# A change to a kernel

A Trainium2 kernel in raw Bass. Each change is traced through the code before it is run; then its result is given, and at the end why.

## The inputs

From the reference program:

~~~python
D_MODEL = 1024
BATCH = 1
SEQ = 256
DEPTH = 2
CHUNK = 64
Q_BLOCK = 128
NORM_EPS = 1e-6
DA_HEADS = 4
DA_HEAD_DIM = 64
DA_V_DIM = 2 * DA_HEAD_DIM
DA_WIDTH = DA_HEADS * DA_V_DIM
ROT_DIM = DA_HEAD_DIM // 4
ROPE_THETA = 500000.0
SSM_GROUP = 16
SSM_GROUPS = 16
SSM_WIDTH = SSM_GROUP * SSM_GROUPS
SSM_STATE = 64
RW_HEADS = 4
RW_HEAD_DIM = 64
RW_WIDTH = RW_HEADS * RW_HEAD_DIM
RW_DECAY_RANK = 32
RW_AAA_RANK = 32
RW_GATE_RANK = 64
RW_LN_EPS = 64e-5
MIX_WIDTH = DA_WIDTH + SSM_WIDTH + RW_WIDTH
DA_COLS = 3 * DA_WIDTH
RW_COLS = 3 * RW_WIDTH + RW_DECAY_RANK + RW_AAA_RANK + RW_GATE_RANK
IN_COLS = DA_COLS + SSM_WIDTH + RW_COLS
PEER_HEADS = 8
N_KEYS = 128
N_EXPERTS = N_KEYS * N_KEYS
PEER_KEY_DIM = 128
PEER_TOPK = 16
PEER_TOKEN_BLOCK = 128
kernel_name = 'hybrid_diffattn_s5_rwkv7_peer'
~~~

The reference program's inputs, by name, type and shape:

~~~text
x: float32 [1, 256, 1024]
positions: int32 [1, 256]
norm_mix: float32 [2, 1024]
w_in: float32 [2, 1024, 2688]
da_q_norm: float32 [2, 4, 2, 64]
da_k_norm: float32 [2, 4, 2, 64]
da_lambda: float32 [2, 4, 64]
da_subln: float32 [2, 128]
ssm_lambda_re: float32 [2, 16, 64]
ssm_lambda_im: float32 [2, 16, 64]
ssm_b_re: float32 [2, 16, 64, 16]
ssm_b_im: float32 [2, 16, 64, 16]
ssm_c_re: float32 [2, 16, 16, 64]
ssm_c_im: float32 [2, 16, 16, 64]
ssm_d: float32 [2, 16, 16]
ssm_log_dt: float32 [2, 16]
ssm_w_glu: float32 [2, 256, 256]
ssm_b_glu: float32 [2, 256]
ssm_out_norm: float32 [2, 256]
rw_mu: float32 [2, 896]
rw_decay_up: float32 [2, 32, 256]
rw_decay_w0: float32 [2, 256]
rw_aaa_up: float32 [2, 32, 256]
rw_aaa_a0: float32 [2, 256]
rw_gate_up: float32 [2, 64, 256]
rw_k_k: float32 [2, 256]
rw_k_a: float32 [2, 256]
rw_r_k: float32 [2, 4, 64]
rw_ln_w: float32 [2, 256]
rw_ln_b: float32 [2, 256]
w_out: float32 [2, 1024, 1024]
norm_ffn: float32 [2, 1024]
peer_w_q: float32 [2, 1024, 2048]
peer_sub_keys: float32 [2, 8, 2, 128, 128]
peer_u: float32 [2, 16384, 1024]
peer_v: float32 [2, 16384, 1024]
~~~

## The kernel

This version passes the check below. Parts that the changes do not touch are left out, as marked.

~~~python
import math
from contextlib import ExitStack
import numpy as np
import concourse.bass as bass
from concourse import mybir
F32 = mybir.dt.float32
I32 = mybir.dt.int32
U32 = mybir.dt.uint32
ALU = mybir.AluOpType
ACT = mybir.ActivationFunctionType
AX = mybir.AxisListType
P = 128
D_MODEL = 1024
SEQ = 256
DEPTH = 2
TILES = SEQ // P
UNITS = DEPTH * TILES
KD = D_MODEL // P
# ... lines 19 to 21 left out
HEADS = 4
HD = 64
# ... lines 24 to 27 left out
PEER_HEADS, NKEYS, TOPK = 8, 128, 16
HM = PEER_HEADS * 2
# ... lines 30 to 39 left out
Q_NAMES = ("q0", "q1", "q2", "q3", "q4", "q5", "q6", "q7")
TOP = ((0,), (1,), (2, 3), (4, 5), (6, 7))
TOP_OF = {hd: g for g, heads in enumerate(TOP) for hd in heads}
TOP_FIRST = {TOPK * heads[0]: g for g, heads in enumerate(TOP)}
# ... lines 44 to 46 left out
DA_COL = [{"da0": 0, "da2": 512, "da4": 1024}] + [{"da0": 1024, "da2": 0, "da4": 512}] * (UNITS - 1)
NARROW = ("bc4", "bc2")
OUT_K = {"out0": 0, "out1": 2, "out2": 4, "out3": 6}
# ... lines 50 to 60 stand in the diff
DIAGS = 8
AHEAD = 4
ORDER = [(0, s) for s in range(LEAD)]
# ... lines 64 to 72 left out
DOTS_AT = {ORDER.index((0, TOPK * b + TOPK - 1)): b for b in range(PEER_HEADS)}
# ... lines 74 to 126 left out
for _n, rows_by in enumerate(ROWS_BY):
# ... lines 128 to 155 left out
        self.sem, self.engine, self.count = sem, engine, 0
    def add(self, instruction):
        instruction.then_inc(self.sem, 1)
        self.count += 1
# ... lines 160 to 162 left out
def build_program(nc, A, out):
    ctx = ExitStack()
    with ctx:
        def sb(name, shape, dt=F32):
            return ctx.enter_context(nc.sbuf_tensor(name, shape, dt))
        def sem(name):
            return ctx.enter_context(nc.semaphore(name))
# ... lines 170 to 174 left out
        q_cm = work[:, 0:2048].rearrange("p (b t) -> p b t", t=P)
# ... lines 176 to 180 left out
        keys_cm = sb("keys_cm", [P, HM, P])
# ... lines 182 to 208 left out
        ident = sb("ident", [P, P])
# ... lines 210 to 212 left out
        eps = sb("eps", [P, 2])
        cum = sb("cum", [P, 2, P + 1])
        state = sb("state", [P, 2, HD])
        state0 = sb("state0", [P, 2, HD])
        rw = {name: sb("rw_" + name, [P, 2, P]) for name in
              ("g", "kk", "a", "al", "bm", "km", "rp", "ep", "em", "eq", "k2", "rk")}
# ... lines 219 to 232 left out
        small_m = sb("small_m", [P, 64])
        small_p = sb("small_p", [P, 32])
        small_a = sb("small_a", [P, 32])
# ... lines 236 to 259 left out
        mT, nT, rbT, rkT = (scratch(512 * i, [HEADS, P]) for i in range(4))
# ... lines 261 to 266 left out
        tok = sb("tok", [P, 3, 2, P])
        rhs = scratch(4608, [HEADS, HD])
        sa = scratch(4864, [HEADS, HD])
# ... lines 270 to 276 left out
        bank_all = ctx.enter_context(nc.psum_tensor("bank", [P, 8, 512], F32))
        bank = [bank_all[:, i, :] for i in range(8)]
        def quad(i):
            return bank[i][:, :].rearrange("p (a t) -> p a t", t=P)
# ... lines 281 to 294 left out
            return 3 if n else 5
        def mask_banks(n):
            return ((2, 3), (4, 5)) if n else ((2, 5), (6, 7))
        def tok_bank(n):
# ... lines 299 to 304 stand in the diff
            r0, k = ROW[name]
            c = r0 + layer * k + i
            return pcol[:, c:c + 1]
# ... lines 308 to 311 left out
        s_early = [sem(f"query{i}_loaded") for i in range(1, PEER_HEADS)]
# ... lines 313 to 315 left out
        chunk_done = sem("chunk_multiplied")
        s_pe, s_act, s_dve, s_pool = sem("pe_own"), sem("act_own"), sem("dve_own"), sem("pool_own")
        st_iota, st_prow, st_pcol, st_ang, st_trig = (sem(f"st_{i}") for i in ("iota", "prow", "pcol", "ang", "trig"))
        st_bd, st_bps, st_done, st_masks, st_cps = (sem(f"st_{i}") for i in ("bd", "bps", "done", "masks", "cps"))
# ... lines 320 to 324 left out
        v_ok, qkT_ps, qT_ok, kT_ok = sem("v_ok"), sem("qkT_ps"), sem("qT_ok"), sem("kT_ok")
        lora_a, lora_in, lora_ps, lora_ok = sem("lora_a"), sem("lora_in"), sem("lora_ps"), sem("lora_ok")
        kk_sq, kk_sd, cum_ok, exps = sem("kk_sq"), sem("kk_sd"), sem("cum_ok"), sem("exps")
# ... lines 328 to 334 stand in the diff
        o_sq_ok, oss_ps, oss_sd, mix_d = (sem(i) for i in ("o_sq_ok", "oss_ps", "oss_sd", "mix_d"))
        x_mid = sem("x_mid")
        f_sd, f_r, f_g, f_h, fT_ps, fT_a, fT_v = (sem(i) for i in ("f_sd", "f_r", "f_g", "f_h", "fT_ps", "fT_a", "fT_v"))
        x_half = sem("x_half")
        key_ps, key_ok = sem("key_ps"), sem("key_ok")
        pq_ok, ps_ps, ps_ok = sem("pq_ok"), sem("ps_ps"), sem("ps_ok")
        bmax_ok, gexp_ok, ids_ok, act_ok, w_ok = (sem(i) for i in ("bmax_ok", "gexp_ok", "ids_ok", "act_ok", "w_ok"))
        s_diag = sem("diag_ready")
        half_done, ffn_done = sem("half_done"), sem("ffn_done")
# ... lines 344 to 349 stand in the diff
        block = ctx.enter_context(nc.Block())
        units = [(n, n // TILES, n % TILES) for n in range(UNITS)]
# ... lines 352 to 373 left out
        def chunk_used(engine, n, name):
            engine.wait_ge(chunk_done, CHUNK_AT[n, name] + 1)
# ... lines 376 to 385 left out
        def _(sp):
            def load(n, name):
                layer, early = n // TILES, (n, name) in EARLY
                if early:
                    i = int(name[1:])
                    slot, loaded = early_slot(n, name), s_early[i - 1]
                else:
                    g = RING_AT[n, name]
                    slot, loaded = wring[:, g % WRING, :], s_w[g % WRING]
                    if g >= WRING:
                        chunk_used(sp, *RPLAN[g - WRING])
                if name == "probs":
                    return
                if name == "keys":
                    dst, src = slot.rearrange("p (a d) -> p a d", d=P), A["peer_sub_keys"][layer].rearrange("h m k d -> k (h m) d")
                elif name in OUT_NAMES:
                    k = OUT_K[name]
                    dst = slot.rearrange("p (k c) -> p k c", c=D_MODEL)
                    src = A["w_out"][layer].rearrange("(k p) n -> p k n", p=P)[:, k:k + 2, :]
                elif name == NARROW[n > 0]:
                    dst = slot[:, 0:KD * P].rearrange("p (k c) -> p k c", c=P)
                    src = A["w_in"][layer].rearrange("(k p) n -> p k n", p=P)[:, :, DA_COLS + 1024:DA_COLS + 1152]
                elif name in DA_NAMES:
                    half_, c0 = int(name[2]) % 2, DA_COL[n][f"da{int(name[2]) // 2 * 2}"]
                    k = 4 * half_
                    dst = slot.rearrange("p (k c) -> p k c", c=512)
                    src = A["w_in"][layer].rearrange("(k p) n -> p k n", p=P)[:, k:k + 4, c0:c0 + 512]
                elif n:
                    i = int(name[-1])
                    table, c0 = (A["peer_w_q"][layer], 512 * (i // 2)) if name in Q_NAMES else (A["w_in"][layer], DA_COLS + 512 * (i // 3))
                    k = 4 * lower_half(name)
                    dst = slot.rearrange("p (k c) -> p k c", c=512)
                    src = table.rearrange("(k p) n -> p k n", p=P)[:, k:k + 4, c0:c0 + 512]
                else:
                    table, c0 = (A["peer_w_q"][layer], 256 * int(name[1])) if name in Q_NAMES else (A["w_in"][layer], DA_COLS + 256 * int(name[2]))
                    dst = slot.rearrange("p (k c) -> p k c", c=256)
                    src = table.rearrange("(k p) n -> p k n", p=P)[:, :, c0:c0 + 256]
                sp.dma_start(dst, src).then_inc(loaded, 16)
            def branch_weights(layer):
                sp.dma_start(lora_w[0:32, :], A["rw_decay_up"][layer]).then_inc(s_late, 16)
                sp.dma_start(lora_w[32:64, :], A["rw_aaa_up"][layer]).then_inc(s_late, 16)
                sp.dma_start(lora_w[64:128, :], A["rw_gate_up"][layer]).then_inc(s_late, 16)
                sp.dma_start(glu_w[:, :, :], A["ssm_w_glu"][layer].rearrange("(k p) n -> p k n", p=P)).then_inc(s_late, 16)
            xv = A["x"][0].rearrange("(t p) d -> t p d", p=P)
            sp.dma_start(x[:, 0, :], xv[0]).then_inc(s_x[0], 16)
            for name, k in VECTORS[0::2]:
                vector(sp, name, k)
            load(0, BC_NAMES[0])
            for n, name in RPLAN[1:]:
                layer = n // TILES
# ... lines 436 to 448 stand in the diff
                if name == (DA_NAMES[4] if n == 0 else BC_NAMES[0]) and n % TILES == 0:
                    if n == 0:
                        sp.dma_start(x[:, 1, :], xv[1]).then_inc(s_x[1], 16)
                    if n:
                        sp.wait_ge(qk_ok, n)
                        sp.wait_ge(f_g, 2 * n)
                        sp.wait_ge(lora_ps, n)
                        sp.wait_ge(glu_ps, n)
                        branch_weights(layer)
                    for j, gain in enumerate(("da_q_norm", "da_k_norm")):
                        src = A[gain][layer].rearrange("h m d -> (h m d)").unsqueeze(0)
                        sp.dma_start(gain_qk[:, j, :], src.broadcast_to([P, 512])).then_inc(s_gain, 16)
                    sp.dma_start(gain_ffn[:, :], A["norm_ffn"][layer:layer + 1, :].broadcast_to([P, D_MODEL])).then_inc(s_gain, 16)
                load(n, name)
            ov = out[0].rearrange("(t p) d -> t p d", p=P)
            for t in range(TILES):
                sp.wait_ge(half_done, UNITS - TILES + t + 1)
                sp.dma_start(ov[t][:, 0:512], x[:, t, 0:512]).then_inc(s_out, 16)
            sp.wait_ge(s_out, 16 * 2 * TILES)
# ... lines 468 to 508 left out
        def _(act):
# ... lines 510 to 516 left out
            def setup_step():
# ... lines 518 to 522 left out
                A_(small[:, 0:1], eps[:, 0:1], ACT.Copy).then_inc(st_step, 1)
                act.wait_ge(st_step, 1)
            def setup_trig():
# ... lines 526 to 530 left out
                A_(small[:, 0:1], eps[:, 0:1], ACT.Copy).then_inc(st_trig, 1)
                act.wait_ge(st_trig, 1)
            def input_map():
                act.wait_ge(st_bps, 1)
                own.add(A_(bT[:, 0:2, :, :].rearrange("p a b c -> p (a b) c"), quad(6), ACT.Copy))
                A_(bT[:, 2:4, :, :].rearrange("p a b c -> p (a b) c"), quad(7), ACT.Copy).then_inc(st_input, 1)
                act.wait_ge(s_act, own.count)
                act.wait_ge(st_input, 1)
            def output_map():
                act.wait_ge(st_fill, 1)
                act.wait_ge(st_cps, 1)
                for a in range(2 * DEPTH):
                    layer, hb_ = a // 2, a % 2
                    for ri in range(2):
                        src = quad(a // 2)[:, 2 * (a % 2) + ri, :].rearrange("p (b q c) -> p b q c", q=2, c=GCH)
                        for q in range(2):
                            ps_ = slice(64 * q, 64 * q + 64)
# ... lines 548 to 550 left out
                A_(small_a[:, 31:32], eps[:, 0:1], ACT.Copy).then_inc(st_done, 1)
                act.wait_ge(st_done, 1)
            def mixing(n, layer, t):
# ... lines 554 to 557 left out
                def decays():
# ... lines 559 to 568 left out
                    A_(small_m[:, 8:9], eps[:, 0:1], ACT.Copy).then_inc(exps, 1)
# ... lines 570 to 628 left out
                def turned_probs(hp):
                    act.wait_ge(aT_ps, 2 * n + hp + 1 if n else 2)
                    aT = probs[:, 1, 2 * hp:2 * hp + 2, 0:kv].rearrange("p a (c t) -> p c a t", t=P)
                    A_(aT, bank[5][:, 0 if n else 256 * hp:2 * kv if n else 256 * hp + 256].rearrange("p (c a t) -> p c a t", a=2, t=P),
                       ACT.Copy).then_inc(aT_ok, 1)
                    act.wait_ge(aT_ok, 2 * n + hp + 1)
                def values():
                    chunk_used(act, n, "da1" if n else "da5")
                    A_(v_tok[:, t, :], bank[v_bank(n)][:, :], ACT.Copy).then_inc(v_ok, 1)
# ... lines 638 to 642 left out
                def o_roots():
                    act.wait_ge(oss_ps, n + 1)
                    A_(normed[:, n % 2, 512:1024], bank[4][:, :], ACT.Sqrt, bias=eps[:, 0:1], scale=1.0 / P).then_inc(oss_sd, 1)
                    act.wait_ge(oss_sd, n + 1)
                def x_length():
                    A_(small_m[:, 1:2], small_m[:, 0:1], ACT.Sqrt, bias=eps[:, 0:1], scale=1.0 / D_MODEL).then_inc(x_sd, 1)
# ... lines 649 to 673 left out
                def product(k):
                    act.wait_ge(pr_ps, NL * n + k)
                    A_(prod[:, :, :], quad(0), ACT.Copy).then_inc(pr_ok, 1)
                    act.wait_ge(pr_ok, NL * n + k)
                def updated(k):
                    act.wait_ge(up_ps, NL * n + k)
                    if k < NL:
                        A_(inv[:, :, :], quad(1), ACT.Copy).then_inc(inv_ok, 1)
                    A_(invT[:, :, :], quad(2), ACT.Copy).then_inc(invT_ok, 1)
                def tokens():
# ... lines 684 to 687 left out
                    A_(tok[:, 2, :, :], quad(tb + 1)[:, 0:2, :], ACT.Copy).then_inc(tok_ok, 1)
                    act.wait_ge(tok_ok, n + 1)
                def solved():
                    act.wait_ge(sa_ps, n + 1)
                    A_(sa[:, :, :], bank[2][:, 0:256].rearrange("p (a t) -> p a t", t=HD), ACT.Copy).then_inc(sa_ok, 1)
                    act.wait_ge(sa_ok, n + 1)
                def deviation():
                    act.wait_ge(var_ps, n + 1)
                    A_(rw["ep"][:, :, :], quad(1)[:, 0:2, :], ACT.Sqrt, bias=eps[:, 1:2], scale=1.0 / HD).then_inc(var_sd, 1)
                    act.wait_ge(var_sd, n + 1)
                def first():
# ... lines 699 to 707 left out
                    A_(raw[:, 0:4, 1:P + 1], quad(2), ACT.Copy).then_inc(raw_ok, 1)
                    s5_fields()
                    chunk_used(act, 0, "bc3")
                    A_(raw[:, 4:8, 1:P + 1], quad(3), ACT.Copy).then_inc(raw_ok, 1)
                    chunk_used(act, 0, "bc4")
                    A_(raw[:, 8:9, 1:P + 1], quad(4)[:, 0:1, :], ACT.Copy).then_inc(raw_ok, 1)
# ... lines 714 to 724 left out
                    product(1)
                    tokens()
                    updated(1)
                    product(2)
                    updated(2)
                    turned_q()
                    product(3)
                    updated(3)
                    softmax(0)
                    product(4)
                    updated(4)
                    softmax(1)
# ... lines 737 to 751 stand in the diff
                if n == 0:
                    first()
                    return
                x_input(act, n)
                own(A_(normed[:, n % 2, :], x[:, t, :], ACT.Square, accum_out=small_m[:, 0:1]))
# ... lines 757 to 762 left out
                A_(raw[:, 0:4, 1:P + 1], bank_all[:, 2:6, 0:P], ACT.Copy).then_inc(raw_ok, 1)
# ... lines 764 to 766 left out
                A_(raw[:, 8:9, 1:P + 1], quad(0)[:, 0:1, :], ACT.Copy).then_inc(raw_ok, 1)
                yield "da0"
                chunk_used(act, n, "bc4")
                A_(raw[:, 4:8, 1:P + 1], bank_all[:, 2:6, 0:P], ACT.Copy).then_inc(raw_ok, 1)
# ... lines 771 to 806 left out
                solved()
# ... lines 808 to 810 left out
            def normed_copied(n):
                act.wait_ge(f_h, n + 1)
                for i in range(2):
                    A_(hb_psum[n][:, i, :], normed[:, n % 2, 512 * i:512 * i + 512], ACT.Copy).then_inc(hb_ok, 1)
            def peer(n, layer, t):
                yield "fT"
                act.wait_ge(fT_ps, 2 * n + 1)
                A_(hb_cm[:, 0:4, :], quad(2), ACT.Copy).then_inc(fT_a, 1)
                act.wait_ge(fT_a, n + 1)
                def key_columns(i):
                    if i < 3:
# ... lines 822 to 845 stand in the diff
                    if g == 0:
                        act.wait_ge(f_r, n + 1)
                    A_(scores[:, 2 * heads[0]:2 * heads[-1] + 2, :], score_bank(n, g)[:, 0:2 * len(heads), :], ACT.Copy,
# ... lines 849 to 854 stand in the diff
                    if g == 0 or g >= LATE_FROM[n]:
                        yield f"exp{g}"
                    act.wait_ge(bmax_ok, NT * n + g + 1)
                    for hd in heads:
                        ins = A_(gate[:, n % 2, TOPK * hd:TOPK * hd + TOPK], best[:, hd, :], ACT.Exp, bias=small_p[:, 16 + hd:17 + hd],
                                 accum_out=small_p[:, 8 + hd:9 + hd])
                        if hd != heads[-1]:
# ... lines 862 to 865 left out
            def gather(n, q0, q1):
                for q in range(q0, q1):
                    r = q + AHEAD
                    if r < ROWS and not ON_DVE[r]:
                        slot, p = ORDER[r][1], PE_ROWS * n + PE_BEFORE[r]
                        act.wait_ge(w_ok, PEER_HEADS * n + slot // TOPK + 1)
                        if p >= DIAGS:
                            act.wait_ge(s_pe_used, p - DIAGS + 1)
                        A_(diag[:, p % DIAGS, :], ident[:, :], ACT.Copy, scale=weight[:, slot:slot + 1]).then_inc(s_diag, 1)
                    if q in DOTS_AT:
                        b = DOTS_AT[q]
                        row_used(act, ROWS * n + q)
                        A_(dots[:, TOPK * b:TOPK * b + TOPK], dots[:, TOPK * b:TOPK * b + TOPK], ACT.Gelu).then_inc(act_ok, 1)
# ... lines 879 to 898 left out
        def _(dve):
            V = nc.vector
            own = Chain(s_dve, dve)
            tt, ts, stt = V.tensor_tensor, V.tensor_scalar, V.scalar_tensor_tensor
            dve.wait_ge(st_iota, 1)
            tt(ident[:], ti[:], pi[:], ALU.is_equal).then_inc(st_masks, 1)
# ... lines 905 to 933 left out
            def setup_angles():
# ... lines 935 to 949 left out
                ts(a1, a1, math.pi / 2, None, ALU.add).then_inc(st_ang, 1)
# ... lines 951 to 969 left out
            def setup_input():
                dve.wait_ge(st_fill, 1)
                dve.wait_ge(st_b, 1)
                for ri in range(2):
                    for q in range(2):
                        ps_ = slice(64 * q, 64 * q + 64)
# ... lines 976 to 983 left out
                for ri, op in ((0, ALU.subtract), (1, ALU.add)):
                    for q in range(2):
                        ps_ = slice(64 * q, 64 * q + 64)
                        dst = bd[ps_, :, ri, :].rearrange("p a (b c) -> p a b c", c=32)[:, :, :, 16 * q:16 * q + 16]
# ... lines 988 to 1015 left out
            def mixing(n, layer, t):
# ... lines 1017 to 1023 left out
                def s5_turn(hf):
# ... lines 1025 to 1035 left out
                    tt(zin[1][:, bs, :], zin[1][:, bs, :], z[1][:, bs, :], ALU.subtract).then_inc(z_ok, 1)
                    dve.wait_ge(z_ok, 2 * n + hf + 1)
# ... lines 1038 to 1083 left out
                def score_max(pairs):
# ... lines 1085 to 1095 left out
                    ts(small_a[:, 8 + 4 * first:12 + 4 * last], small_a[:, 4 * first:4 * last + 4], -SCALE, None, ALU.mult).then_inc(max_ok, len(pairs))
# ... lines 1097 to 1114 left out
                def decay():
# ... lines 1116 to 1122 left out
                    ts(small_m[:, 4:6], cum[:, :, CHUNK], -1.0, None, ALU.mult).then_inc(cum_ok, 1)
                    dve.wait_ge(cum_ok, n + 1)
                def products():
                    dve.wait_ge(kk_sd, n + 1)
                    own(ts(rw["rk"][:, :, :], rw["rk"][:, :, :], 1e-12, None, ALU.max))
# ... lines 1128 to 1132 left out
                    stt(rw["al"][:, :, :], rw["kk"][:, :, :], -1.0, rw["eq"][:, :, :], ALU.mult, ALU.mult)
                    own(tt(rw["bm"][:, :, :], rw["kk"][:, :, :], rw["a"][:, :, :], ALU.mult))
                    own.add(tt(rw["bm"][:, :, :], rw["bm"][:, :, :], rw["em"][:, :, :], ALU.mult))
                    for b in range(2):
                        ins = ts(rw["k2"][:, b, :], rw["a"][:, b, :], -1.0, col("rw_k_a", layer, b), ALU.add, ALU.mult)
# ... lines 1138 to 1140 left out
                    tt(rw["km"][:, :, :], rw["k2"][:, :, :], rw["em"][:, :, :], ALU.mult)
                    tt(rw["rp"][:, :, :], rr, rw["ep"][:, :, :], ALU.mult)
                    own(tt(rw["k2"][:, :, :], rw["k2"][:, :, :], rr, ALU.mult))
# ... lines 1144 to 1154 stand in the diff
                    dve.wait_ge(abkr, n + 1)
                def turned_k():
                    dve.wait_ge(qkT_ps, 2 * n + 2)
# ... lines 1158 to 1166 left out
                def scaled():
                    dve.wait_ge(x_sd, n + 1)
                    own(V.reciprocal(small_m[:, 2:3], small_m[:, 1:2]))
                    ts(normed[:, n % 2, :], x[:, t, :], small_m[:, 2:3], None, ALU.mult).then_inc(h_ok, 1)
# ... lines 1171 to 1190 left out
                def lora_inputs():
                    dve.wait_ge(lora_a, n + 1)
                    ts(rw_lora[64:128, :], rw_lora[64:128, :], 0.5, 0.5, ALU.mult, ALU.add).then_inc(lora_in, 1)
# ... lines 1194 to 1200 left out
                def qk_sums():
                    dve.wait_ge(qk_sq, n + 1)
                    V.tensor_reduce(small_m[:, 16:32], sqs[:, :, :].rearrange("p a (b d) -> p (a b) d", d=HD), AX.X, ALU.add).then_inc(qk_ss, 1)
# ... lines 1204 to 1239 left out
                def rest_masked():
                    nb, kb = mask_banks(n)
                    dve.wait_ge(mats_out, n + 1)
                    for par in range(2):
                        masked_by(rkT, par, quad(kb[par])[:, 0:2, :], incl[:, :])
                        masked_by(nT, par, quad(nb[par])[:, 0:2, :], strict[:, :])
                        masked_by(rbT, par, quad(nb[par])[:, 2:4, :], incl[:, :])
                    dve.wait_ge(s_dve, own.count)
                    V.tensor_copy(small_m[:, 13:14], eps[:, 0:1]).then_inc(all_masked, 1)
                    dve.wait_ge(all_masked, n + 1)
# ... lines 1250 to 1254 left out
                def right_side():
                    dve.wait_ge(rhs_ps, n + 1)
                    for par in range(2):
                        ins = V.tensor_copy(rhs[:, 2 * par:2 * par + 2, :], rhs_half(n, par).rearrange("p (a t) -> p a t", t=HD))
                        if par == 0:
                            own.add(ins)
# ... lines 1261 to 1272 stand in the diff
                    dve.wait_ge(s_dve, own.count)
                    V.tensor_copy(small_m[:, 12:13], eps[:, 0:1]).then_inc(y_ok, 1)
                    dve.wait_ge(y_ok, n + 1)
                def deviations():
                    dve.wait_ge(mean_ps, n + 1)
                    own(stt(rw["y"][:, :, :], quad(0)[:, 0:2, :], -1.0 / HD, rw["y"][:, :, :], ALU.mult, ALU.add))
                    tt(rw["kk"][:, :, :], rw["y"][:, :, :], rw["y"][:, :, :], ALU.mult).then_inc(dev_ok, 1)
                    dve.wait_ge(dev_ok, n + 1)
                    own(tt(rw["k2"][:, :, :], quad(2)[:, 0:2, :], vv, ALU.mult))
                def gated():
                    dve.wait_ge(var_sd, n + 1)
                    own(V.reciprocal(rw["ep"][:, :, :], rw["ep"][:, :, :]))
                    own(tt(rw["y"][:, :, :], rw["y"][:, :, :], rw["ep"][:, :, :], ALU.mult))
                    for b in range(2):
                        ins = ts(rw["y"][:, b, :], rw["y"][:, b, :], col("rw_ln_w", layer, b), col("rw_ln_b", layer, b), ALU.mult, ALU.add)
# ... lines 1288 to 1290 left out
                    tt(mixed[:, 6:8, :], rw["y"][:, :, :], rw["g"][:, :, :], ALU.mult).then_inc(mix_r, 1)
                    dve.wait_ge(mix_r, n + 1)
                def first():
                    masks()
                    x_input(dve, 0)
                    stt(normed[:, 0, :], x[:, 0, :], 1.0, x[:, 0, :], ALU.mult, ALU.mult, accum_out=small_m[:, 0:1]).then_inc(st_ss, 1)
# ... lines 1297 to 1330 left out
                    s5_scan(1)
                    combined(0)
                    combined(1)
# ... lines 1334 to 1344 stand in the diff
                def beside_rows():
                    yield "scale"
                    scaled()
                    yield "turned"
                    turned_h()
                    for name, ks in (("bc1", range(4)), ("bc2", (4,)), ("bc3", (5,)), ("bc4", (6,))):
                        yield name
                        if n == TILES:
                            for k in ks:
# ... lines 1354 to 1420 left out
                for i in range(2):
# ... lines 1422 to 1425 left out
                    else:
                        chunk_used(dve, n, "out3")
                        tt(x[:, t, hs], x[:, t, hs], bank[5][:, :], ALU.add).then_inc(x_mid, 1)
                        dve.wait_ge(x_mid, n + 1)
                    tt(normed[:, n % 2, hs], x[:, t, hs], gain_ffn[:, hs], ALU.mult).then_inc(f_g, 1)
                dve.wait_ge(f_g, 2 * n + 2)
            def peer(n, layer, t):
                yield "q0"
                dve.wait_ge(fT_ps, 2 * n + 2)
                V.tensor_copy(hb_cm[:, 4:8, :], quad(3)).then_inc(fT_v, 1)
                dve.wait_ge(fT_v, n + 1)
# ... lines 1437 to 1439 left out
                ts(normed[:, n % 2, :], normed[:, n % 2, :], small_p[:, 2:3], None, ALU.mult).then_inc(f_h, 1)
# ... lines 1441 to 1443 left out
            def chosen(n, g):
                layer, heads = n // TILES, TOP[g]
                when = "late_" if g >= LATE_FROM[n] else ""
                blocks = range(2 * heads[0], 2 * heads[-1] + 2)
                b0, b1, h0, h1 = 2 * heads[0], 2 * heads[-1] + 2, heads[0], heads[-1] + 1
# ... lines 1449 to 1590 left out
        def _(pe):
            mm, tr = nc.tensor.matmul, nc.tensor.transpose
            def chunk(n, name):
                if (n, name) in EARLY:
                    pe.wait_ge(s_early[int(name[1:]) - 1], 16)
                    return early_slot(n, name)
                i = RING_AT[n, name]
                pe.wait_ge(s_w[i % WRING], 16 * LOADS[n, name])
                return wring[:, i % WRING, :]
# ... lines 1600 to 1634 left out
            def mixing(n, layer, t):
# ... lines 1636 to 1639 left out
                heads = [(2 * par + pr, par, pr, slice(64 * par, 64 * par + 64)) for par in range(2) for pr in range(2)]
                def s5_input(hf):
                    pe.wait_ge(u4_ok, n + 1)
                    dst = s5_in(n, hf)
# ... lines 1644 to 1658 left out
                def s5_glu():
                    pe.wait_ge(gelu_ok, n + 1)
                    for o in range(2):
                        for k in range(2):
                            last = mm(quad(s5b)[:, 2 + o, :], glu_w[:, k, P * o:P * o + P], yg[:, k, :], start=k == 0, stop=k == 1)
                    last.then_inc(glu_ps, 1)
                def s5_sum():
                    pe.wait_ge(glu_sq, n + 1)
                    for k in range(2):
                        last = mm(bank[s5b][:, 0:P], ones[:, :], yg[:, k, :], start=k == 0, stop=k == 1)
                    last.then_inc(gss_ps, 1)
                def score_pair(hp):
                    if n and hp == 0:
                        pe.wait_ge(tok_ok, n + 1)
# ... lines 1673 to 1687 left out
                def lora():
# ... lines 1689 to 1696 left out
                    mm(bank[3][:, 256:512], head_ones[:, :], rw["k2"][:, :, :].rearrange("p b t -> p (b t)"), start=True, stop=True).then_inc(lora_ps, 1)
                def o_length():
                    pe.wait_ge(o_sq_ok, n + 1)
                    mm(bank[4][:, :], ones[:, :], normed[:, n % 2, 0:512], start=True, stop=True).then_inc(oss_ps, 1)
                def attend():
# ... lines 1702 to 1705 left out
                    last.then_inc(chunk_done, 1)
# ... lines 1707 to 1711 left out
                def setup_turns():
# ... lines 1713 to 1716 left out
                    tr(bank[0][:, 0:NROWS], prow[:, :], ident[0:NROWS, 0:NROWS]).then_inc(st_prow, 1)
# ... lines 1718 to 1731 left out
                def c_turns():
# ... lines 1733 to 1736 left out
                    last.then_inc(st_cps, 1)
# ... lines 1738 to 1743 left out
                def qk_turns():
                    pe.wait_ge(qk_ok, n + 1)
                    for i in range(2):
                        for hd in range(HEADS):
                            last = tr(quad(qkb[i])[:, hd, :], qk[:, i, P * hd:P * hd + P], ident[:, :])
                        last.then_inc(qkT_ps, 1)
                def pair_products(pairs):
                    for banks, at, left, right in pairs:
                        for par in range(2):
                            ps_ = slice(64 * par, 64 * par + 64)
# ... lines 1754 to 1756 left out
                def inner_products():
                    pair_products((((0, 1), 0, "bm", "al"), ((0, 1), 2, "al", "bm"))).then_inc(mats, 1)
                def outer_products():
                    nb, kb = mask_banks(n)
                    pair_products(((nb, 0, "km", "al"), (nb, 2, "bm", "rp"), (kb, 0, "km", "rp"))).then_inc(mats_out, 1)
                def token_turns():
                    tb = tok_bank(n)
                    pe.wait_ge(all_masked, n + 1)
# ... lines 1765 to 1768 left out
                def level_product(k):
                    if k == 1:
                        pe.wait_ge(masked, n + 1)
                    mm(quad(0), ident[:, :], ident[:, :].unsqueeze(1).broadcast_to([P, HEADS, P]), start=True, stop=False)
                    if k > 1:
                        pe.wait_ge(inv_ok, (NL - 1) * n + k - 1)
                    pe.wait_ge(ms_ok, NL * n + k)
                    for i in range(HEADS):
                        last = mm(quad(0)[:, i, :], ms[k % 2][:, i, :], inv[:, i, :], start=False, stop=i == HEADS - 1)
                    last.then_inc(pr_ps, 1)
                def level_update(k):
# ... lines 1780 to 1782 left out
                    if k < NL:
                        for i in range(HEADS):
                            mm(quad(1)[:, i, :], invT[:, i, :], prod[:, i, :], start=True, stop=True)
                    for i in range(HEADS):
                        last = mm(quad(2)[:, i, :], prod[:, i, :], invT[:, i, :], start=True, stop=True)
                    last.then_inc(up_ps, 1)
                def right_side():
                    if n:
                        pe.wait_ge(invT_ok, NL * n + NL)
                    else:
                        pe.wait_ge(z_ok, 2)
# ... lines 1794 to 1801 stand in the diff
                    pe.wait_ge(invT_ok, NL * n + NL)
                    for i, par, pr, ps_ in heads:
                        last = mm(bank[2][:, HD * i:HD * i + HD], invT[:, i, :], rhs[:, i, :], start=True, stop=True)
                    last.then_inc(sa_ps, 1)
                def outputs():
# ... lines 1807 to 1819 stand in the diff
                    mm(bank[0][:, 0:256], head_ones[:, :], rw["y"][:, :, :].rearrange("p b t -> p (b t)"), start=True, stop=True).then_inc(mean_ps, 1)
                def variances():
                    pe.wait_ge(dev_ok, n + 1)
                    mm(bank[1][:, 0:256], head_ones[:, :], rw["kk"][:, :, :].rearrange("p b t -> p (b t)"), start=True, stop=True).then_inc(var_ps, 1)
                def first():
# ... lines 1825 to 1853 left out
                    pe.wait_ge(tok_ok, 1)
                    s5_input(0)
                    level_product(2)
# ... lines 1857 to 1859 left out
                    level_product(3)
# ... lines 1861 to 1865 left out
                    pe.wait_ge(z_ok, 1)
                    s5_input(1)
                    level_product(4)
                    to_rows(0, "da5", v_bank(0))
                    level_update(4)
# ... lines 1871 to 1893 stand in the diff
                    pe.wait_ge(mix_r, 1)
                    to_model(0, "out3")
# ... lines 1896 to 1924 left out
                pe.wait_ge(z_ok, 2 * n + 1)
# ... lines 1926 to 1929 left out
                pe.wait_ge(z_ok, 2 * n + 2)
# ... lines 1931 to 1975 left out
                outputs()
# ... lines 1977 to 1988 left out
                pe.wait_ge(mix_r, n + 1)
                to_model(n, "out3")
            def peer(n, layer, t):
# ... lines 1992 to 1998 stand in the diff
                        last.then_inc(chunk_done, 1)
                def turn_half(i):
                    pe.wait_ge(f_g, 2 * n + i + 1)
# ... lines 2002 to 2015 stand in the diff
                def key_scores(g):
                    heads = TOP[g]
# ... lines 2018 to 2023 stand in the diff
                        i = 2 * heads[0] + b
                        last = mm(score_bank(n, g)[:, b, :], q_cm[:, i, :], keys_cm[:, i, :], start=True, stop=True)
                    last.then_inc(ps_ps, 1)
# ... lines 2027 to 2037 stand in the diff
                        to_four(n, name, 0)
# ... lines 2039 to 2044 stand in the diff
                        key_scores(i)
            def gather(n, q0, q1):
                for q in range(q0, q1):
                    if ON_DVE[q]:
                        continue
# ... lines 2050 to 2053 left out
                    elif first:
# ... lines 2055 to 2058 left out
                    mm(bank[6][:, :], d, row[:, 0:512], start=first, stop=end)
                    mm(bank[7][:, :], d, row[:, 512:1024], start=first, stop=end).then_inc(s_pe_used, 1)
# ... lines 2061 to 2091 left out
~~~

## The check

Each version is built for the chip and then run in the instruction-level simulator with its race detector on. The run must end, and the outputs must be finite and agree with the reference within bounds. A version can fail by a data race, a semaphore race, a deadlock, NaN or inf, wrong values, a read of memory that it has not written, or a refusal by the build. The simulator fills memory that was never written with NaN and refuses most reads of bytes that still belong to an earlier tile.

## Change 1, to the kernel above

~~~diff
--- before.py
+++ after.py
@@ -50,11 +50,14 @@
 PLAN = []
 for _n in range(UNITS):
     PLAN += [(_n, name) for name in BC_NAMES + DA_NAMES + ("probs",) + OUT_NAMES]
+    if _n == 0:
+        PLAN += [(_n, "q0"), (_n, "keys")] + [(_n, name) for name in Q_NAMES[1:]]
+        continue
     if _n % TILES == 0:
         PLAN.append((_n, "keys"))
     PLAN += [(_n, name) for name in Q_NAMES]
 CHUNK_AT = {key: i for i, key in enumerate(PLAN)}
-EARLY = {(0, f"q{i}"): 2 * i - 2 for i in range(1, PEER_HEADS)}
+EARLY = {(0, f"q{i}"): 2 * i for i in range(1, PEER_HEADS)}
 RPLAN = [key for key in PLAN if key not in EARLY]
 RING_AT = {key: i for i, key in enumerate(RPLAN)}
 LOADS = {key: sum(RPLAN[j][1] != "probs" for j in range(i % WRING, i + 1, WRING)) for key, i in RING_AT.items()}
@@ -299,6 +302,8 @@
             return 4 if n else 6
         def rhs_half(n, par):
             return bank[par if n else 6 + par][:, 0:P]
+        def key_bank(n, i):
+            return ((0, 1, 4, 5) if n else (0, 4, 5, 0))[i]
         def s5_bank(n):
             return 6 if n == 0 else 4
         def col(name, layer, i):
@@ -328,7 +333,7 @@
         abkr, mats, mats_out, masked, all_masked, tr_ps, tok_ok = sem("abkr"), sem("mats"), sem("mats_out"), sem("masked"), sem("all_masked"), sem("tr_ps"), sem("tok_ok")
         ms_ok, pr_ps, pr_ok, up_ps, inv_ok, invT_ok = (sem(i) for i in ("ms_ok", "pr_ps", "pr_ok", "up_ps", "inv_ok", "invT_ok"))
         rhs_ps, rhs_ok, sa_ps, sa_ok, y_ps, y_ok = (sem(i) for i in ("rhs_ps", "rhs_ok", "sa_ps", "sa_ok", "y_ps", "y_ok"))
-        mean_ps, dev_ok, var_ps, var_sd, rk_ok, mix_r = (sem(i) for i in ("mean_ps", "dev_ok", "var_ps", "var_sd", "rk_ok", "mix_r"))
+        early_ps, mean_ps, dev_ok, var_ps, var_sd, mix_r = (sem(i) for i in ("early_ps", "mean_ps", "dev_ok", "var_ps", "var_sd", "mix_r"))
         u4_ok, bu_ps, z_ok, xs_ok, sy_ps, sy_ok = sem("u4_ok"), sem("bu_ps"), sem("z_ok"), sem("xs_ok"), sem("sy_ps"), sem("sy_ok")
         gelu_ok, glu_ps, glu_th, glu_sq, gss_ps, gss_sd, mix_s = (sem(i) for i in ("gelu_ok", "glu_ps", "glu_th", "glu_sq", "gss_ps", "gss_sd", "mix_s"))
         sc_ps, max_ok, exp_ok, comb_ok, aT_ps, aT_ok = (sem(i) for i in ("sc_ps", "max_ok", "exp_ok", "comb_ok", "aT_ps", "aT_ok"))
@@ -344,6 +349,8 @@
         hb_psum = {0: bank_all[:, 6:8, :], UNITS - 1: bank_all[:, 0:2, :]}
         HB_COPIES = {0: 2, UNITS - 1: 4}
         gathered = bank_all[:, 2:4, :]
+        early_y = bank[7][:, P:3 * P].rearrange("p (a t) -> p a t", t=P)
+        early_state = bank[7][:, 3 * P:4 * P].rearrange("p (a t) -> p a t", t=HD)
         hb_ok = sem("normed_in_psum")
         def dot_in_psum(n, q):
             return n == UNITS - 1 or n == 0 and q < LEAD
@@ -436,13 +443,14 @@
                 if (n, name) == (0, "out2"):
                     sp.wait_ge(st_prow, 1)
                     sp.wait_ge(st_b, 1)
-                    sp.wait_ge(st_cps, 1)
                     sp.wait_ge(st_bps, 1)
-                    for early in ("q1", "q2", "q6", "q7"):
+                    for early in ("q1", "q5", "q6"):
                         load(0, early)
+                    sp.wait_ge(qkT_ps, 2)
+                    load(0, "q7")
                 if (n, name) == (1, "bc0"):
                     sp.wait_ge(mix_s, 1)
-                    for early in ("q3", "q4", "q5"):
+                    for early in ("q2", "q3", "q4"):
                         load(0, early)
                 if (n, name) == (0, BC_NAMES[WRING]):
                     branch_weights(0)
@@ -737,15 +745,18 @@
                     product(5)
                     updated(5)
                     values()
+                    product(6)
                     turned_probs(0)
-                    product(6)
+                    turned_probs(1)
                     updated(6)
-                    turned_probs(1)
+                    own(A_(small_a[:, 30:31], eps[:, 0:1], ACT.Sqrt))
                     o_squares()
+                    solved()
                     o_roots()
-                    solved()
+                    own(A_(small_a[:, 30:31], eps[:, 0:1], ACT.Gelu))
                     s5_gelu()
                     s5_tanh()
+                    own(A_(small_a[:, 30:31], eps[:, 0:1], ACT.Sqrt))
                     s5_root()
                     deviation()
                 yield "square"
@@ -822,24 +833,27 @@
                         act.wait_ge(key_ps, 3 * layer + i + 1)
                     else:
                         chunk_used(act, n, "keys")
-                    A_(keys_cm[:, 4 * i:4 * i + 4, :], quad((0, 1, 4, 5)[i]), ACT.Copy).then_inc(key_ok, 1)
+                    A_(keys_cm[:, 4 * i:4 * i + 4, :], quad(key_bank(n, i)), ACT.Copy).then_inc(key_ok, 1)
                     act.wait_ge(key_ok, 4 * layer + i + 1)
-                if t == 0:
+                if t == 0 and n:
                     key_columns(0)
                     key_columns(1)
                 act.wait_ge(x_mid, n + 1)
                 own(A_(work[:, 0:D_MODEL], x[:, t, :], ACT.Square, accum_out=small_p[:, 0:1]))
                 A_(small_p[:, 1:2], small_p[:, 0:1], ACT.Sqrt, bias=eps[:, 0:1], scale=1.0 / D_MODEL).then_inc(f_sd, 1)
                 act.wait_ge(f_sd, n + 1)
-                if t == 0:
+                if n == 0:
+                    key_columns(0)
+                elif t == 0:
                     key_columns(2)
                     key_columns(3)
                 yield "q1"
                 for g, heads in enumerate(TOP):
                     yield f"s{g}"
                     chunk_used(act, n, Q_NAMES[heads[-1] | 1 if n else heads[-1]])
-                    b0 = 2 * heads[0] % 4
-                    A_(q_cm[:, 2 * heads[0]:2 * heads[-1] + 2, :], bank_all[:, b0:b0 + 2 * len(heads), 0:P] if n else quad(g % 2)[:, 0:2 * len(heads), :],
+                    b0 = 2 * heads[0] % 4 if n else 6
+                    A_(q_cm[:, 2 * heads[0]:2 * heads[-1] + 2, :],
+                       bank_all[:, b0:b0 + 2 * len(heads), 0:P] if n or g == 0 else quad(g % 2)[:, 0:2 * len(heads), :],
                        ACT.Copy).then_inc(pq_ok, 1)
                     act.wait_ge(pq_ok, NT * n + g + 1)
                     act.wait_ge(ps_ps, NT * n + g + 1)
@@ -849,6 +863,8 @@
                        scale=small_p[:, 2:3]).then_inc(ps_ok, 1)
                     act.wait_ge(ps_ok, NT * n + g + 1)
                     if n == 0 and g == 0:
+                        for i in (1, 2, 3):
+                            key_columns(i)
                         normed_copied(0)
             def choosing(n):
                 for g, heads in enumerate(TOP):
@@ -1144,11 +1160,10 @@
                     for b in range(2):
                         ins = ts(rw["rk"][:, b, :], rw["k2"][:, b, :], col("rw_r_k", layer, b), None, ALU.mult)
                     own.add(ins)
-                    if t == 0:
-                        own(V.memset(state[:], 0.0))
-                    for b in range(2):
-                        ins = ts(state0[:, b, :], state[:, b, :], small_m[:, 6 + b:7 + b], None, ALU.mult)
-                    own.add(ins)
+                    if t:
+                        for b in range(2):
+                            ins = ts(state0[:, b, :], state[:, b, :], small_m[:, 6 + b:7 + b], None, ALU.mult)
+                        own.add(ins)
                     own.add(V.tensor_copy(small_m[:, 10:12], rw["ep"][:, :, P - 1]))
                     dve.wait_ge(s_dve, own.count)
                     V.tensor_copy(small_m[:, 12:13], eps[:, 0:1]).then_inc(abkr, 1)
@@ -1261,12 +1276,25 @@
                     dve.wait_ge(s_dve, own.count)
                     ins.then_inc(rhs_ok, 1)
                     dve.wait_ge(rhs_ok, n + 1)
+                def outputs_begun():
+                    dve.wait_ge(early_ps, 1)
+                    V.tensor_copy(rw["y"][:, :, :], early_y)
+                    own(V.tensor_copy(state[:, :, :], early_state))
                 def outputs():
                     dve.wait_ge(y_ps, n + 1)
                     for par in range(2):
                         ps_ = slice(64 * par, 64 * par + 64)
-                        own.add(V.tensor_copy(rw["y"][ps_, :, :], quad(par)[ps_, 0:2, :]))
-                    own(tt(state[:, :, :], state0[:, :, :], bank[2][:, 256:256 + P].rearrange("p (a t) -> p a t", t=HD), ALU.add))
+                        if n == 0:
+                            own.add(tt(rw["y"][ps_, :, :], rw["y"][ps_, :, :], quad(par)[ps_, 0:2, :], ALU.add))
+                        else:
+                            own.add(V.tensor_copy(rw["y"][ps_, :, :], quad(par)[ps_, 0:2, :]))
+                    new_state = bank[2][:, 256:256 + P].rearrange("p (a t) -> p a t", t=HD)
+                    if n == 0:
+                        own(tt(state[:, :, :], state[:, :, :], new_state, ALU.add))
+                    elif t == 0:
+                        own(V.tensor_copy(state[:, :, :], new_state))
+                    else:
+                        own(tt(state[:, :, :], state0[:, :, :], new_state, ALU.add))
                     for b in range(2):
                         ins = ts(state[:, b, :], state[:, b, :], small_m[:, 10 + b:11 + b], None, ALU.mult)
                     own.add(ins)
@@ -1334,11 +1362,12 @@
                     s5_back_re()
                     right_side()
                     s5_back_im()
+                    outputs_begun()
                     o_scale()
                     attended()
                     s5_skip()
+                    outputs()
                     s5_gated()
-                    outputs()
                     deviations()
                     s5_normed()
                     gated()
@@ -1794,8 +1823,9 @@
                     pe.wait_ge(tok_ok, n + 1)
                     for i, par, pr, ps_ in heads:
                         dst = rhs_half(n, par)[:, HD * pr:HD * pr + HD]
-                        mm(dst, rw["al"][ps_, pr, :], state0[ps_, pr, :], start=True, stop=False)
-                        last = mm(dst, nT[:, i, :], tok[:, 0, pr, ps_], start=False, stop=True)
+                        if t:
+                            mm(dst, rw["al"][ps_, pr, :], state0[ps_, pr, :], start=True, stop=False)
+                        last = mm(dst, nT[:, i, :], tok[:, 0, pr, ps_], start=t == 0, stop=True)
                     last.then_inc(rhs_ps, 1)
                 def solve():
                     pe.wait_ge(rhs_ok, n + 1)
@@ -1807,13 +1837,24 @@
                     pe.wait_ge(sa_ok, n + 1)
                     for i, par, pr, ps_ in heads:
                         dst = quad(par)[ps_, pr, :]
-                        mm(dst, state0[ps_, pr, :], rw["rp"][ps_, pr, :], start=True, stop=False)
-                        mm(dst, sa[:, i, :], rbT[:, i, :], start=False, stop=False)
-                        mm(dst, tok[:, 0, pr, ps_], rkT[:, i, :], start=False, stop=True)
+                        if t:
+                            mm(dst, state0[ps_, pr, :], rw["rp"][ps_, pr, :], start=True, stop=False)
+                        mm(dst, sa[:, i, :], rbT[:, i, :], start=t == 0, stop=n == 0)
+                        if n:
+                            mm(dst, tok[:, 0, pr, ps_], rkT[:, i, :], start=False, stop=True)
                         dst = bank[2][ps_, 256 + HD * pr:256 + HD * pr + HD]
-                        mm(dst, tok[:, 1, pr, ps_], sa[:, i, :], start=True, stop=False)
-                        last = mm(dst, tok[:, 2, pr, ps_], tok[:, 0, pr, ps_], start=False, stop=True)
+                        last = mm(dst, tok[:, 1, pr, ps_], sa[:, i, :], start=True, stop=n == 0)
+                        if n:
+                            last = mm(dst, tok[:, 2, pr, ps_], tok[:, 0, pr, ps_], start=False, stop=True)
                     last.then_inc(y_ps, 1)
+                def outputs_begun():
+                    pe.wait_ge(all_masked, 1)
+                    pe.wait_ge(tok_ok, 1)
+                    pe.wait_ge(z_ok, 2)
+                    for i, par, pr, ps_ in heads:
+                        mm(early_y[ps_, pr, :], tok[:, 0, pr, ps_], rkT[:, i, :], start=True, stop=True)
+                        last = mm(early_state[ps_, pr, :], tok[:, 2, pr, ps_], tok[:, 0, pr, ps_], start=True, stop=True)
+                    last.then_inc(early_ps, 1)
                 def means():
                     pe.wait_ge(y_ok, n + 1)
                     mm(bank[2][:, 0:256], head_ones[:, :], rw["rk"][:, :, :].rearrange("p b t -> p (b t)"), start=True, stop=True)
@@ -1871,23 +1912,24 @@
                     level_product(5)
                     level_update(5)
                     right_side()
+                    level_product(6)
                     pe.wait_ge(v_ok, 1)
                     turn_probs(0)
                     turn_probs(1)
-                    level_product(6)
+                    outputs_begun()
                     level_update(6)
                     attend()
+                    solve()
                     o_length()
-                    solve()
                     pe.wait_ge(z_ok, 2)
                     s5_output()
                     outputs()
-                    s5_glu()
                     pe.wait_ge(mix_d, 1)
                     to_model(0, "out0")
-                    s5_sum()
+                    s5_glu()
                     means()
                     to_model(0, "out1")
+                    s5_sum()
                     variances()
                     pe.wait_ge(mix_s, 1)
                     to_model(0, "out2")
@@ -1992,7 +2034,7 @@
                 def turn_keys(i):
                     keys = chunk(n, "keys").rearrange("p (a d) -> p a d", d=P)
                     for b in range(4):
-                        last = tr(quad((0, 1, 4, 5)[i])[:, b, :], keys[:, 4 * i + b, :], ident[:, :])
+                        last = tr(quad(key_bank(n, i))[:, b, :], keys[:, 4 * i + b, :], ident[:, :])
                     if i < 3:
                         last.then_inc(key_ps, 1)
                     else:
@@ -2002,14 +2044,29 @@
                     for k in range(4 * i, 4 * i + 4):
                         last = tr(quad(2 + i)[:, k % 4, :], normed[:, n % 2, P * k:P * k + P], ident[:, :])
                     last.then_inc(fT_ps, 1)
+                def first_query(ks):
+                    w = chunk(0, "q0").rearrange("p (k c) -> p k c", c=256)
+                    for j in range(2):
+                        for k in ks:
+                            last = mm(bank[6 + j][:, 0:P], w[:, k, P * j:P * j + P], hb_cm[:, k, :], start=k == 0, stop=k == KD - 1)
+                    if ks[-1] == KD - 1:
+                        last.then_inc(chunk_done, 1)
                 yield "fsc"
                 turn_half(0)
-                if t == 0:
+                if n == 0:
+                    pe.wait_ge(fT_a, 1)
+                    first_query((0, 1))
+                elif t == 0:
                     turn_keys(0)
                     turn_keys(1)
                 yield "fT"
                 turn_half(1)
-                if t == 0:
+                if n == 0:
+                    first_query((2, 3))
+                    turn_keys(0)
+                    pe.wait_ge(fT_v, 1)
+                    first_query((4, 5, 6, 7))
+                elif t == 0:
                     pe.wait_ge(x_mid, n + 1)
                     turn_keys(2)
                     turn_keys(3)
@@ -2018,6 +2075,8 @@
                     pe.wait_ge(pq_ok, NT * n + g + 1)
                     if t == 0 and g == (0 if n else 2):
                         pe.wait_ge(key_ok, 4 * layer + 4)
+                    elif n == 0 and g == 0:
+                        pe.wait_ge(key_ok, 1)
                     if g >= (2 if n else 4):
                         pe.wait_ge(ps_ok, NT * n + g - (1 if n else 3))
                     for b in range(2 * len(heads)):
@@ -2027,11 +2086,19 @@
                 for hd, name in enumerate(Q_NAMES):
                     yield name
                     g = TOP_OF[hd]
-                    if hd == 0:
+                    if hd == 0 and n:
                         pe.wait_ge(fT_a, n + 1)
                         pe.wait_ge(fT_v, n + 1)
                         if t == 0:
                             pe.wait_ge(key_ok, 4 * layer + 2)
+                    if n == 0 and hd == 0:
+                        key_scores(0)
+                        pe.wait_ge(x_mid, 1)
+                        for i in (1, 2, 3):
+                            if i == 3:
+                                pe.wait_ge(key_ok, 1)
+                            turn_keys(i)
+                        continue
                     if n:
                         if g > 1 and hd == TOP[g][0]:
                             pe.wait_ge(pq_ok, NT * n + g)
@@ -2039,6 +2106,7 @@
                     else:
                         if g > 1 and hd == TOP[g][0]:
                             pe.wait_ge(pq_ok, NT * n + g - 1)
+                            pe.wait_ge(key_ok, 4)
                         to_columns(n, name, g % 2, hd - TOP[g][0])
                     for i in SCORES_AT[n > 0].get(hd, ()):
                         yield f"s{i}"
~~~

### Trace

1. The diff in order.
   - PLAN: for unit 0, q0 comes before keys. EARLY offsets move from 2i-2 to 2i.
   - key_bank gives (0,4,5,0) for n=0 and (0,1,4,5) otherwise.
   - Semaphore rk_ok becomes early_ps.
   - early_y is bank 7 columns 128:384; early_state is bank 7 columns 384:512.
   - SP: the st_cps wait goes, q7 waits on qkT_ps 2, and q2, q3, q4 load at (1, bc0).
   - ACT mixing: the tail is reordered and table-priming activations write small_a[:,30:31].
   - ACT peer: key columns are reordered, and q_cm group 0 reads banks 6 and 7.
   - DVE: state0 is used only for t=1. outputs_begun is new, and outputs adds for n=0.
   - PE: right_side and outputs lose their zero-state terms. outputs_begun and first_query are new. The tail and the key turns are reordered.

2. Chunk counting. Unit 0 now plans q0, then keys, then q1. On PE, first_query((4,5,6,7)) increments chunk_done for q0, and turn_keys(3) increments it later, during hd 0. The order matches CHUNK_AT. ACT waits for q0 before its group 0 copy and for keys in key_columns(3). RING_AT and LOADS are derived from the same list, so these counts agree.

3. Early slots. The old first batch q1,q2,q6,q7 had offsets 0,2,10,12. The new q1,q5,q6 have 2,10,12, and q7 has 14 behind `sp.wait_ge(qkT_ps, 2)`. The later batch had 4,6,8 and still has 4,6,8. Only 14 is new and only 0 is dropped, along with st_cps. early_slot is left out, so the bytes behind offset 14 cannot be checked. qkT_ps reaches 2 in qk_turns, which needs only DA chunks planned before out2, so SP does not close a cycle.

4. first_query. For j=0 and 1 it accumulates k=0,1, then 2,3, then 4..7 in banks 6 and 7, columns 0:128, with start only at k=0. Between the parts PE writes bank 3 (turn_half(1)) and bank 0 (turn_keys(0)). By the Trainium skill's PSUM page, a start clears bits only in its own bank and quadrants, so the partial sums survive. hb_cm[:,0:4] is guarded by fT_a 1 and hb_cm[:,4:8] by fT_v 1. The source `bank_all[:, 6:8, 0:P]` has b0=6 and two heads' halves, a shape of [P,2,128]. normed_copied writes these banks only after ACT's own pq_ok wait. This closes.

5. Keys, n=0. key_columns(0) waits key_ps 1 and raises key_ok to 1. key_scores(0) reads keys_cm blocks 0 and 1, which lie in columns 0:4, behind key_ok 1. turn_keys(1) and (2) write banks 4 and 5 after x_mid 1. turn_keys(3) reuses bank 0 after key_ok 1. ACT then raises key_ok to 4, and q2 in bank 0 waits `pe.wait_ge(key_ok, 4)`. There is no cycle. `continue` skips SCORES_AT for hd 0. Whether group 0 is also listed under a later head is on a left-out line and stays open.

6. State algebra. For t=0 the old state0 was zero. In n=0, y is the early part (tok0 with rkT) plus the sa·rbT part, and state is early_state plus tok1·sa, then scaled by small_m[:,10:12]. For n=2, sa·rbT has start=True, rkT is added, and state is copied. For n=1 and 3 the old form remains. right_side uses start=t==0 when the al term is absent. No accumulation begins without a start.

7. DVE outputs_begun. The first copy carries no increment. The second goes through own() and its wait, and ScalarE/VectorE queues are strict FIFO. Both reads have one PSUM input and an SBUF output. rw["y"] and state are written before outputs() reads them. This closes.

8. Tail order. PE runs attend, solve, o_length, s5_output, outputs, out0, s5_glu, means, out1, s5_sum. DVE runs attended, s5_skip, outputs, s5_gated, deviations, s5_normed. y_ok precedes means. glu_sq comes from the gating step before deviations, and s5_sum waits on it without needing var_ps. ACT has solved before o_roots, matching PE's solve before o_length. No deadlock is visible.

9. Bank 7 around outputs_begun. Question: who else touches bank 7 when PE writes it? `rhs_half(0,1)` is `bank[7][:, 0:P]`. PE right_side writes it and raises rhs_ps. DVE right_side waits rhs_ps 1, copies bank 6 and then bank 7 into rhs, and only then raises rhs_ok. PE outputs_begun writes bank 7 columns 128:512 on both partition halves after `all_masked 1`, `tok_ok 1` and `z_ok 2`. None of these is rhs_ok; the rhs_ok wait stands in solve(), later on PE.

10. Could an intervening wait supply that order? PE runs level_product(6), v_ok 1, turn_probs(0), turn_probs(1), outputs_begun.
    - level_product(6) waits inv_ok 5 from ACT updated(5), and ms_ok 6.
    - DVE's printed order is combined(0), combined(1), s5_back_re, right_side, s5_back_im, outputs_begun. No level mask follows combined(1) by name, and `s5_turn`'s z_ok is earlier.
    - v_ok comes from ACT values().
    - The body of turn_probs is left out. What it must have is the combined probabilities, and combined(1) precedes DVE right_side.
    - ACT's turned_probs waits aT_ps 2 before its first read for n=0, so turn_probs(1) cannot depend on that copy.

    No printed line carries DVE's completion of the bank 7 read to PE. After combined(1), DVE does s5_back_re and then reads bank 7, while PE is free to run the early products.

11. Does it matter that the columns are disjoint (0:128 against 128:512)? The Trainium skill's PSUM page says a TensorE write and a VectorE read of one bank and quadrant collide even at disjoint columns, with wrong reads and an error, and asks for guarding by bank and quadrant. Both accesses cover all four quadrants. The bytes do not overlap, so only the bank rule is broken.

12. Reverse direction: DVE's read of early_y and early_state waits early_ps. The next PE write to bank 7 is first_query, after f_g, which follows it on DVE. This side closes.

13. Weighing. The unordered pair in steps 9 to 11 is the fault met first: PE's early products in bank 7 beside DVE's copy of rhs_half(0,1). The hidden early_slot, SCORES_AT and turn_probs lines leave doubt either way. The forecast is a PSUM bank conflict reported as a data race.

Verdict before the run: it fails with a data race (chance of passing: 38 in 100).

### Result

The version failed with a data race.

~~~text
PsumBankConflict: PSUM bank conflict (core 0): DVE READ(bank) and the earlier PE WRITE(bank) both use PSUM bank 7, partitions 0-31, and nothing orders them: the earlier instruction is PE instruction #301 and engine DVE is only synchronized with PE instructions through #288.
Prior Instruction I-11490 :  PE Matmult out=[dt.float32@bank_set+4032:[[4096, 64], [1, 64]]] in=[dt.float32@tok_set+128:[[768, 128], [1, 64]], dt.float32@tok_set+640:[[768, 128], [1, 64]]] start_tensor_calc=True stop_tensor_calc=True tile_size=(128, 64) tile_position=(0, 0) 
Current Instruction I-7002 : DVE TensorCopy out=[dt.float32@work_set+4736:[[5120, 128], [1, 128]]] in=[dt.float32@bank_set+3584:[[4096, 128], [1, 128]]]  update:S[rhs_ok]++1
~~~

## Trying a fix

Steps 9 to 11 found it. DVE I-7002 reads `rhs_half(0, 1)` at 3584 = 7*512; PE I-11490, instruction #301, writes `early_state` at 4032 = 3584 + 448. DVE is synchronized only through #288. PE needs `rhs_ok` 1 before its first early product.

~~~diff
--- before.py
+++ after.py
@@ -1849,4 +1849,5 @@
                     last.then_inc(y_ps, 1)
                 def outputs_begun():
+                    pe.wait_ge(rhs_ok, 1)
                     pe.wait_ge(all_masked, 1)
                     pe.wait_ge(tok_ok, 1)
~~~

DVE raises `rhs_ok` on its bank 7 copy after awaiting the bank 6 copy, so the wait orders both reads before the early products. DVE `right_side` needs `rhs_ps`, raised earlier on PE, and stands before DVE `outputs_begun`, so no printed line closes a cycle. Likely `s5_back_re` needs nothing from later PE work. The main risk is a second fault in the left-out early slots or score banks. Chance of passing: 70 in 100.

The patched version passed the check.

The run confirms that the one added wait removes the reported conflict with no deadlock; the patched version was not run on a chip. It cures the fault. The early products, and `level_update(6)` and `attend()` behind them on PE, now wait until DVE has done its bank 7 copy in `right_side`, which stands after `s5_back_re`. Calling PE `outputs_begun()` after `solve()` would also order it, later. The forecast's "after awaiting the bank 6 copy" is false: `dve.wait_ge(s_dve, own.count)` stands after the bank 7 copy, whose completion alone matters here.

## Why change 1 failed

The deciding rule is the Trainium skill's PSUM page: a TensorE write and a VectorE read of one bank and quadrant collide at any address, with wrong reads and an error. A chip run is exposed whenever the two overlap.

Before the change the same products ran in PE `outputs()`, into banks 0 to 2, after the wait for `rhs_ok` in `solve()`. The hoisted products run three calls ahead of that wait.

The trace in hindsight. The forecast was right, by the real cause. Steps 9 to 11 decided it, and they hold.

Step 10 left the body of `turn_probs` open; the message settles that nothing in it orders DVE's copy. Step 3 (`early_slot`), step 5 (`SCORES_AT`), step 8 (where `glu_sq` is raised) and step 12 ("The next PE write to bank 7 is first_query") rest on left-out lines. The patched version keeps that code and passes, which settles them for the simulator only. Step 7 leans on queue order, though `own()` also waits on the second copy. Step 4's "two heads' halves" is false: `TOP[0]` holds one head, and the source is that head's two halves; the shape it gives is right.

To carry over. When matmuls are hoisted ahead of an existing wait into spare columns of a PSUM bank, list every other engine's access to that bank in the quadrants written and find the wait that orders each one before or after the new write; disjoint columns do not help in a shared bank and quadrant.
